# A change to a kernel

A Trainium2 kernel in Tile for eight cores. Each change is traced through the code before it is run; then its result is given, and at the end why.

## The inputs

From the reference program:

~~~python
D_MODEL = 1024
BATCH = 1
SEQ = 512
DEPTH = 1
HEAD_DIM = 64
MOBA_HEADS = 8
NSA_HEADS = 8
NSA_GROUPS = 2
NSA_HPG = NSA_HEADS // NSA_GROUPS
N_HEADS_TOTAL = MOBA_HEADS + NSA_HEADS
MOBA_WIDTH = MOBA_HEADS * HEAD_DIM
NSA_WIDTH = NSA_HEADS * HEAD_DIM
NSA_KV_WIDTH = NSA_GROUPS * HEAD_DIM
MOBA_BLOCK = 256
MOBA_TOPK = 3
CMP_LEN = 32
CMP_STRIDE = 16
CMP_HIDDEN = 256
SEL_BLOCK = 64
SEL_TOPN = 16
WINDOW = 512
NUM_BUCKETS = 32
MAX_DISTANCE = 1024
Q_CHUNK = 64
EPS = 1e-6
NEG = -1e30
BIG = 1e30
SPLIT_SIZES = (MOBA_WIDTH, MOBA_WIDTH, MOBA_WIDTH, MOBA_WIDTH, NSA_WIDTH, NSA_KV_WIDTH, NSA_KV_WIDTH, NSA_KV_WIDTH, NSA_KV_WIDTH, NSA_KV_WIDTH, NSA_KV_WIDTH, 3 * NSA_HEADS, NSA_WIDTH, 2 * D_MODEL)
IN_WIDTH = sum(SPLIT_SIZES)
kernel_name = 'hybrid_moba_nsa_gated_block'
_drawn_inputs = setup_float32
def setup_float32(seed: int = 0) -> dict:
    key = jax.random.key(0)
    ks = jax.random.split(key, 19)
    def normal(k, shape, s):
        return jax.random.normal(k, shape, jnp.float32) * s
    def gain(k, shape):
        return 1.0 + 0.1 * jax.random.normal(k, shape, jnp.float32)
    L = DEPTH
    flat = CMP_LEN * HEAD_DIM
    return {
        'x': normal(ks[0], (BATCH, SEQ, D_MODEL), 1.0),
        'norm_w': gain(ks[1], (L, D_MODEL)),
        'w_in': normal(ks[2], (L, D_MODEL, IN_WIDTH), D_MODEL ** -0.5),
        'q_norm_a': gain(ks[3], (L, HEAD_DIM)),
        'k_norm_a': gain(ks[4], (L, HEAD_DIM)),
        'q_norm_b': gain(ks[5], (L, HEAD_DIM)),
        'k_norm_cmp': gain(ks[6], (L, HEAD_DIM)),
        'k_norm_sel': gain(ks[7], (L, HEAD_DIM)),
        'k_norm_win': gain(ks[8], (L, HEAD_DIM)),
        'cmp_pos_k': normal(ks[9], (L, CMP_LEN, HEAD_DIM), 0.1),
        'cmp_w1_k': normal(ks[10], (L, flat, CMP_HIDDEN), flat ** -0.5),
        'cmp_w2_k': normal(ks[11], (L, CMP_HIDDEN, HEAD_DIM), CMP_HIDDEN ** -0.5),
        'cmp_pos_v': normal(ks[12], (L, CMP_LEN, HEAD_DIM), 0.1),
        'cmp_w1_v': normal(ks[13], (L, flat, CMP_HIDDEN), flat ** -0.5),
        'cmp_w2_v': normal(ks[14], (L, CMP_HIDDEN, HEAD_DIM), CMP_HIDDEN ** -0.5),
        'rel_bias': normal(ks[15], (NUM_BUCKETS, N_HEADS_TOTAL), 0.5),
        'w_branch_a': normal(ks[16], (L, MOBA_WIDTH, D_MODEL), MOBA_WIDTH ** -0.5),
        'w_branch_b': normal(ks[17], (L, NSA_WIDTH, D_MODEL), NSA_WIDTH ** -0.5),
        'w_out': normal(ks[18], (L, D_MODEL, D_MODEL), D_MODEL ** -0.5),
    }
def setup_float32(seed=0):
    import zlib
    import numpy as np
    out = dict(_drawn_inputs(seed))
    spreads = {}
    factors = {'norm_w': 3.103,
     'q_norm_a': 8.0,
     'k_norm_a': 8.0,
     'q_norm_b': 8.0,
     'k_norm_cmp': 8.0,
     'k_norm_sel': 8.0,
     'k_norm_win': 8.0,
     'cmp_pos_k': 8.0,
     'cmp_pos_v': 7.002}
    for name, (base, spread) in spreads.items():
        noise = np.random.default_rng([zlib.crc32(name.encode()), seed]).standard_normal(out[name].shape)
        drawn = base * np.exp(spread * noise) if base else spread * noise
        out[name] = jnp.asarray(drawn.astype(out[name].dtype))
    for name, factor in factors.items():
        out[name] = (out[name] * factor).astype(out[name].dtype)
    return out
def setup_inputs():
    return {k: jnp.asarray(v).astype(jnp.bfloat16) for k, v in setup_float32(0).items()}
~~~

## The kernel

This version passes the check below.

~~~python
import math
import numpy as np
import concourse.bass as bass
from concourse import mybir
from concourse.libnrt import PhysicalAddress, get_dma_mask_from_physical, logical_to_physical_core_id
from concourse.masks import make_identity
BF = mybir.dt.bfloat16
F16 = mybir.dt.float16
F32 = mybir.dt.float32
ALU = mybir.AluOpType
ACTF = mybir.ActivationFunctionType
AX = mybir.AxisListType
GROUPS = [list(range(8))]
EPS = 1e-6
NEG = -1e30
ORDER = """
qk0:T e2:P rsh:P kvs:V rc:P qk1:T sq0:S kvd:V s60:V kv_send:P vz0:T t60:V sq1:S r60:P s61:V t61:V r61:P
parps:T vz1:T qn0:V va1:S sk1:S part:V vd0:V va0:S s81:V th1:S gk:V th0:S vd1:P t81:V qn1:V sk0:S kt0:T
r81:P cw:T th2:S tg0:V zs0:V va3:S qt1:T ke0:V va2:S rb:T qe1:V th3:S loads:V kt1:T cwin:V rbe:S kn1:P
qt0:T zs1:V ch1:T ch0:T ke1:S qe0:V tg1:V s80:V S00:T rv:P S01:T hp0:S nt1:T R00:V hp1:S t80:P R01:V
S02:T hr_send:P E00:S r80:P zt1:T R02:V ne1:S gm1:T c00:V ze1:V E02:S N00:P kn0:V E01:S g0:V c02:V g1:V
N02:P c01:V S20:T S03:T g2:V S23:T gc1:S R20:V nt0:T g3:P R03:V T02:T E20:S N01:P S22:T V02:V gm0:T g4:P
E03:S c20:V R22:V N20:P R23:V gt:S gx1:P E22:S gg:V ne0:V E23:S T01:T c22:V co:T gc0:V T20:T N22:P S10:T
P02:T ck:S V01:S S13:T V20:V c23:V cq:S gx0:P R10:V S21:T P20:T gk1_:S R13:V T00:T T22:T S11:T V00:S
P01:T R21:V V22:S crk:P S12:T vc:P P00:T N23:V gk0_:S zt0:T crp:P R12:V T23:T E21:S g_send:P ckn:P ze0:V
P22:T E12:S V23:V ct:T c21:V c03:V P23:T cke:V E13:S N03:P N21:V cl:T c12:V R11:V T21:T E10:S csc:V N12:P
V21:V T03:T E11:S cmx:V P21:T c10:V c13:V csu:V V03:S N10:P T12:T N13:V c11:V cex:S V12:V T13:T N11:P
crs:V P12:T crc:V V13:S T10:T P03:T crm:V V10:V cnm:V T11:T fa:V cT:T V11:S P13:T cTe:V ya_send:P P11:T
P10:T cP:T fb:V yka:V yb_send:P spin16:T aps1:T aps0:T ykb:V m11:V bps0:T m10:V bps1:T m20:V bps2:T m21:V
bps3:T mT0:V mT1:P m22:V out00:T m23:V mT2:V out01:T mT3:V out02:T out03:T out10:T res0:V out11:T out12:T
out13:T res1:V
"""
def input_shard_spec():
    return {}
def _bucket(dist):
    nf = np.maximum(dist, 16).astype(np.float32)
    large = 16 + (np.log(nf / np.float32(16)) / np.float32(math.log(64)) * np.float32(16)).astype(np.int32)
    return np.where(dist < 16, dist, np.minimum(large, 31))
def _bf16(a):
    import ml_dtypes
    return np.ascontiguousarray(a.astype(ml_dtypes.bfloat16))
def kernel(tc, ins, outs):
    nc = tc.nc
    out = outs[0]
    V, S, P, T = nc.vector, nc.scalar, nc.gpsimd, nc.tensor
    x = ins["x"]
    w_in = ins["w_in"]
    onehot = np.zeros((32, 512), np.float32)
    onehot[_bucket(511 - np.arange(512)), np.arange(512)] = 1.0
    onehot_d = nc.inline_tensor(_bf16(onehot), name="onehot")
    t = np.arange(512)
    cst = np.zeros((128, 128), np.float32)
    cmn = np.where((np.arange(31) * 16 + 31)[None] <= t[:, None], 0.0, NEG).astype(np.float32)
    cst[:, 0:124] = cmn.reshape(4, 128, 31).transpose(1, 0, 2).reshape(128, 124)
    cst[:, 124:128] = (t >= 31).astype(np.float32).reshape(4, 128).T
    cst_d = nc.inline_tensor(cst, name="cst")
    par_np = np.zeros((2, 128, 2), np.float32)
    par_np[0, 0:64] = par_np[1, 64:128] = (0.25, 0.125)
    half_d = nc.inline_tensor(par_np, name="half")
    bias_dram = nc.dram_tensor("bias_scratch", [2, 640], BF)
    with (
        tc.sbuf_pool(name="const", bufs=1) as cp,
        tc.sbuf_pool(name="wts", bufs=1) as wp,
        tc.sbuf_pool(name="act", bufs=1) as ap_,
        tc.sbuf_pool(name="work", bufs=3) as wk,
        tc.sbuf_pool(name="flow", bufs=12) as fl,
        tc.psum_pool(name="mm", bufs=4) as pm,
        tc.psum_pool(name="tp", bufs=2) as pt,
        tc.psum_pool(name="pv", bufs=2) as pv,
        tc.manual_schedule(),
    ):
        xt = ap_.tile([128, 4, 1024], BF, name="xt")
        xr = x[0].rearrange("(k p) c -> p k c", p=128)
        wi = w_in[0].rearrange("(k p) c -> p k c", p=128)
        wkv = wp.tile([128, 8, 128], BF, name="wkv")
        wqk = wp.tile([128, 8, 192], BF, name="wqk")
        wvz = wp.tile([128, 8, 195], BF, name="wvz")
        wgm = wp.tile([128, 8, 256], BF, name="wgm")
        par8 = cp.tile([8, 128], BF, name="par8")
        par = cp.tile([16, 128], BF, name="par")
        nc.sync.dma_start(out=xt[:, 0], in_=xr[:, 0])
        S.dma_start(out=xt[:, 1], in_=xr[:, 1])
        nc.sync.dma_start(out=par8[:], in_=ins["norm_w"][0].rearrange("(k p) -> k p", p=128))
        S.dma_start(out=xt[:, 2], in_=xr[:, 2])
        oh = cp.tile([32, 512], BF, name="oh")
        S.dma_start(out=oh[:], in_=onehot_d[:, :])
        nc.sync.dma_start(out=xt[:, 3], in_=xr[:, 3])
        pid_v = nc.vector.partition_id()
        lv = pid_v % 4
        grp_v = (pid_v // 4) * 4
        fin = ap_.tile([128, 8, 2, 256], BF, name="fin")
        V.memset(fin[:], 0.0)
        mhalf = cp.tile([128, 8], F32, name="mhalf")
        V.memset(mhalf[:], -0.5)
        bsb = cp.tile([2, 640], BF, name="bsb")
        V.memset(bsb[:, 512:640], NEG)
        idb = cp.tile([128, 128], BF, name="idb")
        make_identity(nc, idb[:])
        pid = nc.sync.partition_id()
        nc.sync.dma_start(out=wkv[:], in_=wi[:, :, bass.ds(pid * 128 + 2560, 128)])
        for s, c0 in enumerate((0, 2048, 512)):
            nc.sync.dma_start(out=wqk[:, :, 64 * s : 64 * s + 64], in_=wi[:, :, bass.ds(pid * 64 + c0, 64)])
        pid_p = nc.gpsimd.partition_id()
        relb = cp.tile([32, 2], BF, name="relb")
        rb = ins["rel_bias"].rearrange("b (s h) -> b s h", s=2)
        P.dma_start(out=relb[:], in_=rb[:, :, bass.ds(pid_p, 1)].rearrange("b s h -> b (s h)"))
        kvr = ap_.tile([128, 8, 4, 64], F16, name="kvr")
        hr = ap_.tile([128, 8, 124], F16, name="hr")
        grecv = ap_.tile([128, 8, 2, 64], BF, name="grecv")
        yrecv = ap_.tile([128, 2, 8, 64], BF, name="yrecv")
        all_cm = tc.collective(
            replica_groups=GROUPS, shared_outs=[kvr[:], hr[:], grecv[:], yrecv[:], fin[:]], sems=7
        )
        cc = all_cm.__enter__()
        sem_of = dict(zip(("kv", "hr", "ya", "g", "yb"), cc.sems))
        lj_p = pid_p % 4
        for b, nme in enumerate(("cmp_pos_k", "cmp_pos_v")):
            P.dma_start(out=par[8:16, 64 * b : 64 * b + 64], in_=ins[nme][0, bass.ds(lj_p * 8, 8), :])
        for j, n, nme in (
            (0, 1, "q_norm_a"),
            (1, 3, "q_norm_b"),
            (4, 1, "k_norm_a"),
            (5, 1, "k_norm_sel"),
            (6, 1, "k_norm_win"),
            (7, 1, "k_norm_cmp"),
        ):
            P.dma_start(
                out=par[j : j + n, :].rearrange("o (h d) -> o h d", h=2),
                in_=ins[nme][:, None, :].broadcast_to([n, 2, 64]),
            )
        for s, c0 in enumerate((1024, 1536, 3352)):
            nc.sync.dma_start(out=wvz[:, :, 64 * s : 64 * s + 64], in_=wi[:, :, bass.ds(pid * 64 + c0, 64)])
        nc.sync.dma_start(out=wvz[:, :, 192:195], in_=wi[:, :, bass.ds(pid * 3 + 3328, 3)])
        cstt = cp.tile([128, 128], F32, name="cstt")
        cmask = cstt[:, 0:124].rearrange("p (a b) -> p a b", a=4)
        rowvt = cstt[:, 124:128]
        mk = cp.tile([128, 2], F32, name="mk")
        w1c = wp.tile([128, 8, 256], BF, name="w1c")
        w2c = wp.tile([128, 2, 2, 64], BF, name="w2c")
        ub = cp.tile([128, 2, 512], BF, name="ub")
        wa = wp.tile([128, 4, 1024], BF, name="wa")
        wb = wp.tile([128, 4, 1024], BF, name="wb")
        wout = wp.tile([128, 8, 1024], BF, name="wout")
        xs = wp.tile([128, 512], BF, name="xs")
        hT = ap_.tile([128, 8, 512], F16, name="hT")
        ss = ap_.tile([128, 4], F32, name="ss")
        ms = ap_.tile([128, 4], F32, name="ms")
        rs = ap_.tile([128, 4], F32, name="rs")
        rsh = ap_.tile([128, 4], F32, name="rsh")
        e2 = ap_.tile([128, 4], F32, name="e2")
        nw32 = cp.tile([128, 8], F32, name="nw32")
        idf = cp.tile([128, 128], F16, name="idf")
        def square_dve(i):
            sqj = wk.tile([128, 1024], BF, name="sqj")
            V.tensor_tensor_reduce(sqj[:], xt[:, i], xt[:, i], 1.0, 0.0, ALU.mult, ALU.add, ss[:, i : i + 1])
        def square_act(i):
            sqj = wk.tile([128, 1024], BF, name="sqj")
            S.activation(out=sqj[:], in_=xt[:, i], func=ACTF.Square, accum_out=ss[:, i : i + 1])
        def row_factor(c):
            V.tensor_scalar(ms[:, c], ss[:, c], 1.0 / 1024, EPS, ALU.mult, ALU.add)
            P.tensor_tensor(out=rs[:, c], in0=ms[:, c], in1=mhalf[:, c], op=ALU.pow)
        warm = pv.tile([128, 128], F32, name="pv")
        def warm_up(n):
            for _ in range(n):
                T.matmul(warm[:], lhsT=idb[:], rhs=idb[:], start=True, stop=True)
        warm_up(18)
        square_dve(0)
        square_act(1)
        for i in range(4):
            if i:
                warm_up(4)
            hpa = pm.tile([128, 5, 128], BF, name="mm")
            hpb = pt.tile([128, 3, 128], BF, name="tp")
            for k in range(8):
                T.transpose(hpa[:, k] if k < 5 else hpb[:, k - 5], xt[:, i, 128 * k : 128 * k + 128], idb[:])
            if i == 0:
                nwps = pv.tile([128, 8], BF, name="pv")
                T.transpose(nwps[:], par8[:], idb[0:8, 0:8])
                V.tensor_copy(nw32[:], nwps[:])
            tok = slice(128 * i, 128 * i + 128)
            V.tensor_tensor(
                out=hT[:, 0:5, tok], in0=hpa[:], in1=nw32[:, 0:5, None].broadcast_to([128, 5, 128]), op=ALU.mult
            )
            for k in range(5, 8):
                S.activation(out=hT[:, k, tok], in_=hpb[:, k - 5], func=ACTF.Copy, scale=nw32[:, k : k + 1])
            if i == 1:
                row_factor(slice(0, 2))
        bps = pm.tile([2, 512], F32, name="mm")
        T.matmul(bps[:], lhsT=relb[:], rhs=oh[:], start=True, stop=True)
        square_dve(2)
        square_act(3)
        S.copy(bsb[:, 0:512], bps[:])
        row_factor(slice(2, 4))
        kvps = pv.tile([128, 4, 2, 64], F32, name="pv")
        kvs = ap_.tile([128, 2, 4, 256], F16, name="kvs")
        def send(name, dst, src, shape=None, **pattern):
            recv = sem_of[name]
            inc = cc.remote_dma_broadcast_einops(dst if shape is None else shape, src, remote_sem=recv, **pattern)
            cc.wait_inc(recv, inc, acquire=[dst])
            return cc.last_trigger
        def after(dep, d):
            tc.add_manual_dep(
                d.ins,
                dep.ins.name,
                mybir.DependencyInfo(mybir.DependencyClass.Sync, mybir.DependencyReason.DATA),
                reason="the exchange goes first",
            )
        for i in range(4):
            tok = slice(128 * i, 128 * i + 128)
            for k in range(8):
                T.matmul(kvps[:, i], lhsT=hT[:, k, tok], rhs=wkv[:, k], start=k == 0, stop=k == 7)
        S.copy(idf[:], idb[:])
        for h in range(2):
            nc.sync.dma_start(
                out=ub[:, h],
                in_=bass.AP(bsb.tensor, bsb[h : h + 1, 127:128].offset, [[bsb[:].ap[0][0], 1], [-1, 128], [1, 512]]),
            )
        part = cp.tile([128, 16], F32, name="part")
        posT = part[:, 8:16]
        gk = cp.tile([128, 4], F32, name="gk")
        vall = ap_.tile([128, 4, 2, 64], BF, name="vall")
        zs = ap_.tile([128, 4, 2, 64], F16, name="zs")
        zsT = ap_.tile([128, 2, 512], F16, name="zsT")
        tg = ap_.tile([128, 4, 3], F32, name="tg")
        rv = ap_.tile([128, 4], F32, name="rv")
        qT = ap_.tile([128, 512], F16, name="qT")
        kaT = ap_.tile([64, 512], F16, name="kaT")
        qkn = ap_.tile([128, 4, 3, 64], F16, name="qkn")
        th = ap_.tile([128, 4, 131], F32, name="th")
        sqk = ap_.tile([128, 2, 4, 64], F32, name="sqk")
        s8 = ap_.tile([128, 8], F32, name="s8")
        t8 = ap_.tile([128, 8], F32, name="t8")
        r8 = ap_.tile([128, 8], F32, name="r8")
        kn = ap_.tile([128, 2, 4, 64], F16, name="kn")
        nkT = ap_.tile([128, 2, 512], F16, name="nkT")
        vdup = ap_.tile([128, 2, 4, 2, 64], F16, name="vdup")
        win = ap_.tile([128, 31, 8], F16, name="win")
        hp = ap_.tile([128, 4, 31], F16, name="hp")
        hsum = ap_.tile([128, 2, 124], F32, name="hsum")
        hx = ap_.tile([128, 124], F32, name="hx")
        hu = ap_.tile([128, 124], F32, name="hu")
        hth = ap_.tile([128, 124], F32, name="hth")
        hg = ap_.tile([128, 4, 31], F16, name="hg")
        ckv = ap_.tile([32, 2, 64], F32, name="ckv")
        vcmp = ap_.tile([32, 2, 64], BF, name="vcmp")
        kcs = ap_.tile([32, 64], F32, name="kcs")
        ssk = ap_.tile([32, 1], F32, name="ssk")
        rk = ap_.tile([32, 2], F32, name="rk")
        kcn = ap_.tile([32, 64], F16, name="kcn")
        kcT = ap_.tile([128, 32], F16, name="kcT")
        sc = ap_.tile([128, 4, 31], F32, name="sc")
        mc = ap_.tile([128, 4], F32, name="mc")
        pc = ap_.tile([128, 4, 31], BF, name="pc")
        pcT = ap_.tile([32, 4, 128], BF, name="pcT")
        rsum = ap_.tile([128, 4, 4], F32, name="rsum")
        rinv = ap_.tile([128, 4, 4], F32, name="rinv")
        gsend = ap_.tile([128, 2, 512], BF, name="gsend")
        gcol = ap_.tile([128, 2, 512], F32, name="gcol")
        rcol = ap_.tile([128, 4, 128], BF, name="rcol")
        rrow = ap_.tile([128, 512], F32, name="rrow")
        ysend = ap_.tile([128, 2, 512], BF, name="ysend")
        yk = ap_.tile([128, 2, 4, 64], BF, name="yk")
        live = {}
        count = {}
        step = {}
        def evac(eng, dst, src, scale=None):
            if eng is S:
                if scale is None:
                    S.copy(dst, src)
                else:
                    S.activation(out=dst, in_=src, func=ACTF.Copy, scale=scale)
            elif scale is None:
                eng.tensor_copy(dst, src)
            else:
                eng.tensor_scalar(dst, src, scale, None, ALU.mult)
        def add(name):
            def reg(f):
                step[name] = f
                return f
            return reg
        @add("kvs")
        def _(e):
            V.tensor_tensor(
                out=kvs[:, :, 0].rearrange("p g (t d) -> p g t d", t=4),
                in0=kvps[:].rearrange("p t g d -> p g t d"),
                in1=rs[:, None, :, None].broadcast_to([128, 2, 4, 64]),
                op=ALU.mult,
            )
        @add("kvd")
        def _(e):
            live["kvd"] = e.tensor_copy(kvs[:, :, 1:4], kvs[:, :, 0:1].broadcast_to([128, 2, 3, 256]))
        @add("loads")
        def _(e):
            lj = pid % 4
            for b, nme in enumerate(("cmp_w1_k", "cmp_w1_v")):
                d = nc.sync.dma_start(
                    out=w1c[64 * b : 64 * b + 64],
                    in_=ins[nme][0, bass.ds(lj * 512, 512), :].rearrange("(l d) h -> d l h", d=64),
                )
                if b == 0:
                    after(live["kvd"], d)
            for dst, src in (
                (mk[:], half_d[bass.ds(pid % 2, 1)].rearrange("o p t -> p (o t)")),
                (cstt[:], cst_d[:, :]),
                (w2c[:, 0], ins["cmp_w2_k"][0].rearrange("(a p) d -> p a d", p=128)),
                (w2c[:, 1], ins["cmp_w2_v"][0].rearrange("(a p) d -> p a d", p=128)),
                (wgm[:], wi[:, :, bass.ds(pid * 256 + 3864, 256)]),
                (wa[:, 0:2], ins["w_branch_a"][0].rearrange("(r p) n -> p r n", p=128)[:, 0:2]),
            ):
                nc.sync.dma_start(out=dst, in_=src)
        @add("kv_send")
        def _(e):
            send(
                "kv",
                kvr[:],
                kvs[:].rearrange("p g s f -> p (g s) f"),
                kvr[:].rearrange("p r t d -> p r (t d)"),
                rearrange="R p S f -> S p R f",
            )
        @add("e2")
        def _(e):
            e.tensor_scalar(e2[:], ms[:], EPS, None, ALU.mult)
        @add("rsh")
        def _(e):
            e.tensor_scalar(rsh[:], rs[:], 0.5, None, ALU.mult)
        @add("parps")
        def _(e):
            live["parps"] = pt.tile([128, 16], BF, name="tp")
            T.transpose(live["parps"][:], par[:], idb[0:16, 0:16])
        @add("part")
        def _(e):
            V.tensor_copy(part[:], live["parps"][:])
        @add("gk")
        def _(e):
            V.scalar_tensor_tensor(gk[:], part[:, 0:4], 0.125, part[:, 4:8], ALU.mult, ALU.mult)
        def own(p):
            @add(f"qk{p}")
            def _(e):
                g = pm.tile([128, 2, 256], F32, name="mm")
                for t in range(2):
                    tok = slice(256 * p + 128 * t, 256 * p + 128 * t + 128)
                    for k in range(8):
                        T.matmul(g[:, t, 0:192], lhsT=hT[:, k, tok], rhs=wqk[:, k], start=k == 0, stop=k == 7)
                live["qk", p] = g[:, :, 0:192].rearrange("p t (a d) -> p t a d", d=64)
            @add(f"sq{p}")
            def _(e):
                live["sq", p] = wk.tile([128, 2, 3, 64], F32, name="sq")
                S.activation(out=live["sq", p][:], in_=live["qk", p], func=ACTF.Square)
            @add(f"s6{p}")
            def _(e):
                live["s6", p] = wk.tile([128, 2, 3], F32, name="s6")
                e.tensor_reduce(live["s6", p][:], live["sq", p][:], AX.X, ALU.add)
            @add(f"t6{p}")
            def _(e):
                live["t6", p] = wk.tile([128, 2, 3], F32, name="t6")
                e.scalar_tensor_tensor(
                    live["t6", p][:],
                    live["s6", p][:],
                    1.0 / 64,
                    e2[:, 2 * p : 2 * p + 2, None].broadcast_to([128, 2, 3]),
                    ALU.mult,
                    ALU.add,
                )
            @add(f"r6{p}")
            def _(e):
                live["r6", p] = wk.tile([128, 2, 3], F32, name="r6")
                P.tensor_tensor(
                    out=live["r6", p][:].rearrange("p a b -> p (a b)"),
                    in0=live["t6", p][:].rearrange("p a b -> p (a b)"),
                    in1=mhalf[:, 0:6],
                    op=ALU.pow,
                )
            @add(f"qn{p}")
            def _(e):
                e.tensor_tensor(
                    out=qkn[:, 2 * p : 2 * p + 2],
                    in0=live["qk", p],
                    in1=live["r6", p][:, :, :, None].broadcast_to([128, 2, 3, 64]),
                    op=ALU.mult,
                )
            tok2 = slice(256 * p, 256 * p + 256)
            @add(f"qt{p}")
            def _(e):
                live["qt", p] = pt.tile([128, 2, 128], F16, name="tp")
                for t in range(2):
                    T.transpose(live["qt", p][:, t], qkn[:, 2 * p + t, 0:2], idf[:])
            @add(f"qe{p}")
            def _(e):
                evac(e, qT[:, tok2], live["qt", p][:].rearrange("p a b -> p (a b)"))
            @add(f"kt{p}")
            def _(e):
                live["kt", p] = pt.tile([64, 2, 128], F16, name="tp")
                for t in range(2):
                    T.transpose(live["kt", p][:, t], qkn[:, 2 * p + t, 2], idf[:])
            @add(f"ke{p}")
            def _(e):
                evac(e, kaT[:, tok2], live["kt", p][:].rearrange("p a b -> p (a b)"), gk[0:64, 0:1])
            @add(f"vz{p}")
            def _(e):
                g = pm.tile([128, 2, 256], F32, name="mm")
                live["vz", p] = g
                for t in range(2):
                    tok = slice(256 * p + 128 * t, 256 * p + 128 * t + 128)
                    for k in range(8):
                        T.matmul(g[:, t, 0:195], lhsT=hT[:, k, tok], rhs=wvz[:, k], start=k == 0, stop=k == 7)
            for t in range(2):
                @add(f"th{2 * p + t}")
                def _(e, t=t, i=2 * p + t):
                    S.activation(out=th[:, i], in_=live["vz", p][:, t, 64:195], func=ACTF.Tanh, scale=rsh[:, i : i + 1])
                @add(f"va{2 * p + t}")
                def _(e, t=t, i=2 * p + t):
                    S.activation(
                        out=vall[:, i],
                        in_=live["vz", p][:, t, None, 0:64].broadcast_to([128, 2, 64]),
                        func=ACTF.Copy,
                        scale=rs[:, i : i + 1],
                    )
            @add(f"zs{p}")
            def _(e):
                V.scalar_tensor_tensor(
                    zs[:, 2 * p : 2 * p + 2].rearrange("p t b d -> p t (b d)"),
                    th[:, 2 * p : 2 * p + 2, 0:128],
                    1.0,
                    live["vz", p][:, :, 64:192],
                    ALU.add,
                    ALU.mult,
                )
            @add(f"tg{p}")
            def _(e):
                e.scalar_tensor_tensor(
                    tg[:, 2 * p : 2 * p + 2],
                    th[:, 2 * p : 2 * p + 2, 128:131],
                    1.0,
                    rs[:, 2 * p : 2 * p + 2, None].broadcast_to([128, 2, 3]),
                    ALU.add,
                    ALU.mult,
                )
        own(0)
        own(1)
        def silu_t(b):
            @add(f"zt{b}")
            def _(e):
                live["zt", b] = pt.tile([128, 4, 128], F16, name="tp")
                for i in range(4):
                    for h in range(2):
                        T.transpose(live["zt", b][64 * h : 64 * h + 64, i], zs[:, i, b], idf[:])
            @add(f"ze{b}")
            def _(e):
                evac(e, zsT[:, b], live["zt", b][:].rearrange("p a b -> p (a b)"), mk[:, b : b + 1])
        silu_t(0)
        silu_t(1)
        def received_key(a):
            c = slice(4 * a, 4 * a + 4)
            @add(f"sk{a}")
            def _(e):
                S.activation(out=sqk[:, a], in_=kvr[:, 2 + 2 * a], func=ACTF.Square)
            @add(f"s8{a}")
            def _(e):
                e.tensor_reduce(s8[:, c], sqk[:, a], AX.X, ALU.add)
            @add(f"t8{a}")
            def _(e):
                e.tensor_scalar(t8[:, c], s8[:, c], 1.0 / 64, EPS, ALU.mult, ALU.add)
            @add(f"r8{a}")
            def _(e):
                P.tensor_tensor(out=r8[:, c], in0=t8[:, c], in1=mhalf[:, 0:4], op=ALU.pow)
            @add(f"kn{a}")
            def _(e):
                e.tensor_tensor(
                    out=kn[:, a], in0=kvr[:, 2 + 2 * a], in1=r8[:, c, None].broadcast_to([128, 4, 64]), op=ALU.mult
                )
            @add(f"nt{a}")
            def _(e):
                live["nt", a] = pt.tile([128, 512], F16, name="tp")
                for i in range(4):
                    T.transpose(live["nt", a][64:128, 128 * i : 128 * i + 128], kn[:, a, i], idf[:])
            @add(f"ne{a}")
            def _(e):
                evac(e, nkT[64:128, a], live["nt", a][64:128], gk[64:128, 1 + a : 2 + a])
            @add(f"vd{a}")
            def _(e):
                evac(e, vdup[:, a], kvr[:, 3 + 2 * a][:, :, None, :].broadcast_to([128, 4, 2, 64]))
        received_key(0)
        received_key(1)
        @add("cw")
        def _(e):
            live["cw"] = pm.tile([128, 528], F16, name="mm")
            for i in range(4):
                for b in range(2):
                    T.transpose(live["cw"][64 * b : 64 * b + 64, 128 * i : 128 * i + 128], kvr[:, b, i], idf[:])
        @add("cwin")
        def _(e):
            e.tensor_tensor(
                out=win[:],
                in0=live["cw"][:, bass.ds(lv * 8, 496)].rearrange("p (c l) -> p c l", l=16)[:, :, 0:8],
                in1=posT[:, None, :].broadcast_to([128, 31, 8]),
                op=ALU.add,
            )
        def hidden(b):
            @add(f"ch{b}")
            def _(e):
                live["ch", b] = pm.tile([128, 2, 32], F32, name="mm")
                pb = slice(64 * b, 64 * b + 64)
                for hh in range(2):
                    for l in range(8):
                        T.matmul(
                            live["ch", b][:, hh, 0:31],
                            lhsT=w1c[pb, l, 128 * hh : 128 * hh + 128],
                            rhs=win[pb, :, l],
                            start=l == 0,
                            stop=l == 7,
                        )
            @add(f"hp{b}")
            def _(e):
                evac(e, hp[:, 2 * b : 2 * b + 2], live["ch", b][:, :, 0:31])
        hidden(0)
        hidden(1)
        @add("hr_send")
        def _(e):
            trigger = send("hr", hr[:], hp[:].rearrange("p a c -> p (a c)"), repeat="R p f -> S p R f")
            war = ins["w_branch_a"][0].rearrange("(r p) n -> p r n", p=128)
            after(trigger, nc.sync.dma_start(out=wa[:, 2:4], in_=war[:, 2:4]))
            nc.sync.dma_start(out=wb[:], in_=ins["w_branch_b"][0].rearrange("(r p) n -> p r n", p=128))
            nc.sync.dma_start(out=wout[:], in_=ins["w_out"][0].rearrange("(r p) n -> p r n", p=128))
            for h in range(2):
                nc.sync.dma_start(
                    out=xs[64 * h : 64 * h + 64, :], in_=x[0, bass.ds(pid * 64, 64), 512 * h : 512 * h + 512]
                )
        @add("g0")
        def _(e):
            e.tensor_tensor(
                out=hsum[:], in0=hr[:, bass.ds(grp_v, 2), :], in1=hr[:, bass.ds(grp_v + 2, 2), :], op=ALU.add
            )
        @add("g1")
        def _(e):
            e.tensor_tensor(out=hx[:], in0=hsum[:, 0], in1=hsum[:, 1], op=ALU.add)
        @add("g2")
        def _(e):
            e.tensor_tensor(out=hu[:], in0=hx[:], in1=hx[:], op=ALU.mult)
        @add("g3")
        def _(e):
            e.tensor_scalar(hu[:], hu[:], 0.044715, 1.0, ALU.mult, ALU.add)
        @add("g4")
        def _(e):
            e.tensor_tensor(out=hu[:], in0=hu[:], in1=hx[:], op=ALU.mult)
        @add("gt")
        def _(e):
            S.activation(out=hth[:], in_=hu[:], func=ACTF.Tanh, scale=math.sqrt(2.0 / math.pi))
        @add("gg")
        def _(e):
            e.scalar_tensor_tensor(hg[:].rearrange("p a c -> p (a c)"), hth[:], 1.0, hx[:], ALU.add, ALU.mult)
        @add("co")
        def _(e):
            live["co"] = pm.tile([32, 2, 64], F32, name="mm")
            for b in range(2):
                for hh in range(2):
                    T.matmul(live["co"][0:31, b], lhsT=hg[:, 2 * b + hh], rhs=w2c[:, b, hh], start=hh == 0, stop=hh == 1)
        @add("ck")
        def _(e):
            S.activation(out=ckv[0:31], in_=live["co"][0:31], func=ACTF.Copy, scale=0.5)
        @add("cq")
        def _(e):
            S.activation(out=kcs[0:31], in_=ckv[0:31, 0], func=ACTF.Square, accum_out=ssk[0:31])
        @add("vc")
        def _(e):
            evac(e, vcmp[0:31], ckv[0:31, 1, None, :].broadcast_to([31, 2, 64]))
        @add("crk")
        def _(e):
            e.tensor_scalar(rk[0:31, 0:1], ssk[0:31], 1.0 / 64, EPS, ALU.mult, ALU.add)
        @add("crp")
        def _(e):
            P.tensor_tensor(out=rk[0:31, 1:2], in0=rk[0:31, 0:1], in1=mhalf[0:31, 0:1], op=ALU.pow)
        @add("ckn")
        def _(e):
            e.tensor_scalar(kcn[0:31], ckv[0:31, 0], rk[0:31, 1:2], None, ALU.mult)
        @add("ct")
        def _(e):
            live["ct"] = pt.tile([128, 32], F16, name="tp")
            T.transpose(live["ct"][64:128, 0:31], kcn[0:31], idf[0:31, 0:31])
        @add("cke")
        def _(e):
            evac(e, kcT[64:128, 0:31], live["ct"][64:128, 0:31], gk[64:128, 3:4])
        @add("cl")
        def _(e):
            live["cl"] = pm.tile([128, 4, 32], F32, name="mm")
            for i in range(4):
                T.matmul(
                    live["cl"][:, i, 0:31],
                    lhsT=qT[64:128, 128 * i : 128 * i + 128],
                    rhs=kcT[64:128, 0:31],
                    start=True,
                    stop=True,
                )
        @add("csc")
        def _(e):
            e.tensor_tensor(out=sc[:], in0=live["cl"][:, :, 0:31], in1=cmask, op=ALU.add)
        @add("cmx")
        def _(e):
            e.tensor_reduce(mc[:], sc[:], AX.X, ALU.max)
        @add("csu")
        def _(e):
            e.tensor_tensor(out=sc[:], in0=sc[:], in1=mc[:, :, None].broadcast_to([128, 4, 31]), op=ALU.subtract)
        @add("cex")
        def _(e):
            S.activation(out=pc[:], in_=sc[:], func=ACTF.Exp)
        @add("crs")
        def _(e):
            e.tensor_reduce(rsum[:, :, 3], pc[:], AX.X, ALU.add)
        @add("rv")
        def _(e):
            e.tensor_tensor(out=rv[:], in0=rowvt, in1=tg[:, :, 0], op=ALU.mult)
        @add("crc")
        def _(e):
            e.reciprocal(rinv[:, :, 3], rsum[:, :, 3])
        @add("crm")
        def _(e):
            e.tensor_tensor(out=rinv[:, :, 3], in0=rinv[:, :, 3], in1=rv[:], op=ALU.mult)
        @add("cnm")
        def _(e):
            e.tensor_tensor(out=pc[:], in0=pc[:], in1=rinv[:, :, 3:4].broadcast_to([128, 4, 31]), op=ALU.mult)
        @add("cT")
        def _(e):
            live["cT"] = pt.tile([32, 4, 128], BF, name="tp")
            for i in range(4):
                T.transpose(live["cT"][0:31, i], pc[:, i], idb[:])
        @add("cTe")
        def _(e):
            evac(e, pcT[0:31], live["cT"][0:31])
        def accumulate(b, i, lhsT, rhs):
            key = min(b, 1)
            if ("o", key) not in live:
                live["o", key] = pv.tile([128, 512], F32, name="pv")
            total = 10 if key == 0 else 24
            n = count[key] = count.get(key, 0) + 1
            T.matmul(
                live["o", key][:, 128 * i : 128 * i + 128], lhsT=lhsT, rhs=rhs, start=n == 1, stop=n == total
            )
        @add("cP")
        def _(e):
            for i in range(4):
                accumulate(1, i, vcmp[0:31].rearrange("p h d -> p (h d)"), pcT[0:31, i])
        def attend(b, i):
            n = 128 * (i + 1)
            k = f"{b}{i}"
            @add("S" + k)
            def _(e):
                q, kk = (qT[0:64], kaT[:, 0:n]) if b == 0 else (qT[64:128], nkT[64:128, b - 1, 0:n])
                live["S", b, i] = pm.tile([128, 512], F32, name="mm")
                T.matmul(
                    live["S", b, i][:, 0:n], lhsT=q[:, 128 * i : 128 * i + 128], rhs=kk, start=True, stop=True
                )
            @add("R" + k)
            def _(e):
                live["sb", b, i] = fl.tile([128, 512], F32, name="sb")
                live["nm", b, i] = fl.tile([128, 1], F32, name="nm")
                V.tensor_tensor_reduce(
                    live["sb", b, i][:, 0:n],
                    live["S", b, i][:, 0:n],
                    ub[:, min(b, 1), 384 - 128 * i : 512],
                    -1.0,
                    3e38,
                    ALU.add,
                    ALU.min,
                    live["nm", b, i][:],
                )
            @add("E" + k)
            def _(e):
                live["pr", b, i] = fl.tile([128, 512], BF, name="pr")
                S.activation(
                    out=live["pr", b, i][:, 0:n],
                    in_=live["sb", b, i][:, 0:n],
                    func=ACTF.Exp,
                    bias=live["nm", b, i][:],
                    scale=-1.0,
                    accum_out=rsum[:, i, b : b + 1],
                )
            @add("c" + k)
            def _(e):
                e.reciprocal(rinv[:, i, b : b + 1], rsum[:, i, b : b + 1])
            @add("N" + k)
            def _(e):
                pr = live["pr", b, i]
                factor = rs[:, i : i + 1] if b == 0 else tg[:, i, b : b + 1]
                e.tensor_scalar(pr[:, 0:n], pr[:, 0:n], rinv[:, i, b : b + 1], factor, ALU.mult, ALU.mult)
            @add("T" + k)
            def _(e):
                live["T", b, i] = pt.tile([128, 4, 128], BF, name="tp")
                for j in range(i + 1):
                    T.transpose(live["T", b, i][:, j], live["pr", b, i][:, 128 * j : 128 * j + 128], idb[:])
            @add("V" + k)
            def _(e):
                live["pT", b, i] = fl.tile([128, 4, 128], BF, name="pT")
                evac(e, live["pT", b, i][:, 0 : i + 1], live["T", b, i][:, 0 : i + 1])
            @add("P" + k)
            def _(e):
                vv = vall if b == 0 else vdup[:, b - 1]
                for j in range(i + 1):
                    accumulate(b, i, vv[:, j].rearrange("p h d -> p (h d)"), live["pT", b, i][:, j])
        for b in range(3):
            for i in range(4):
                attend(b, i)
        @add("fa")
        def _(e):
            V.tensor_tensor(out=ysend[:, 0], in0=live["o", 0][:], in1=zsT[:, 0], op=ALU.mult)
        @add("fb")
        def _(e):
            V.tensor_tensor(out=ysend[:, 1], in0=live["o", 1][:], in1=zsT[:, 1], op=ALU.mult)
        def exchange_y(name, b):
            @add(name + "_send")
            def _(e):
                send(name, yrecv[:, b], ysend[:, b], rearrange="R p (S t) -> S p R t")
        exchange_y("ya", 0)
        exchange_y("yb", 1)
        @add("rc")
        def _(e):
            P.tensor_copy(rcol[:], rs[:, :, None].broadcast_to([128, 4, 128]))
        @add("rb")
        def _(e):
            live["rb"] = pm.tile([128, 512], F32, name="mm")
            for i in range(4):
                T.matmul(live["rb"][:, 128 * i : 128 * i + 128], lhsT=rcol[:, i], rhs=idb[:], start=True, stop=True)
        @add("rbe")
        def _(e):
            evac(e, rrow[:], live["rb"][:])
        def gate(a):
            @add(f"gm{a}")
            def _(e):
                live["gm", a] = pm.tile([128, 512], F32, name="mm")
                for k in range(8):
                    T.matmul(
                        live["gm", a][:], lhsT=wgm[:, k, 128 * a : 128 * a + 128], rhs=hT[:, k], start=k == 0, stop=k == 7
                    )
            @add(f"gc{a}")
            def _(e):
                evac(e, gcol[:, a], live["gm", a][:])
            @add(f"gx{a}")
            def _(e):
                e.tensor_tensor(out=gcol[:, a], in0=gcol[:, a], in1=rrow[:], op=ALU.mult)
            @add(f"gk{a}_")
            def _(e):
                S.activation(out=gsend[:, a], in_=gcol[:, a], func=ACTF.Tanh, scale=0.5)
        gate(0)
        gate(1)
        @add("g_send")
        def _(e):
            send("g", grecv[:], gsend[:], rearrange="R p a (S t) -> S p R a t")
        gv = grecv[:].rearrange("p r a t -> p (r a) t")
        xsv = xs[:].rearrange("p (c n) -> p c n", c=2)
        fin_sems = cc.sems[5:7]
        m1 = ap_.tile([128, 8, 64], F32, name="m1")
        m2 = ap_.tile([128, 8, 64], F32, name="m2")
        mT = ap_.tile([128, 8, 64], BF, name="mT")
        res = ap_.tile([128, 2, 256], BF, name="res")
        def spin(n):
            if "warm" not in live:
                live["warm"] = pv.tile([128, 128], F32, name="pv")
            for _ in range(n):
                T.matmul(live["warm"][:], lhsT=idb[:], rhs=idb[:], start=True, stop=True)
        def pairs(b):
            @add("yk" + "ab"[b])
            def _(e):
                V.tensor_tensor(out=yk[:, b], in0=yrecv[:, b, 0:8:2], in1=yrecv[:, b, 1:8:2], op=ALU.add)
        pairs(0)
        pairs(1)
        def branch(name, w, b, ns):
            @add(name)
            def _(e):
                live[name] = pm.tile([128, len(ns), 64], F32, name="mm")
                for n in ns:
                    for r in range(4):
                        T.matmul(
                            live[name][:, n - ns[0]],
                            lhsT=w[:, r, 128 * n : 128 * n + 128],
                            rhs=yk[:, b, r],
                            start=r == 0,
                            stop=r == 3,
                        )
        def merge(q):
            h, qs = q // 2, slice(2 * q, 2 * q + 2)
            if q % 2 == 0:
                branch(f"aps{h}", wa, 0, range(4 * h, 4 * h + 4))
                @add(f"m1{h}")
                def _(e):
                    hs = slice(4 * h, 4 * h + 4)
                    V.scalar_tensor_tensor(m1[:, hs], gv[:, hs], 1.0, live[f"aps{h}"][:], ALU.add, ALU.mult)
            branch(f"bps{q}", wb, 1, range(2 * q, 2 * q + 2))
            @add(f"m2{q}")
            def _(e):
                V.scalar_tensor_tensor(
                    m2[:, qs], gv[:, 8 + 2 * q : 10 + 2 * q], 1.0, live[f"bps{q}"][:], ALU.add, ALU.mult
                )
            @add(f"mT{q}")
            def _(e):
                e.tensor_tensor(out=mT[:, qs], in0=m1[:, qs], in1=m2[:, qs], op=ALU.add)
        for q in range(4):
            merge(q)
        def out_columns(c):
            def part(q):
                @add(f"out{c}{q}")
                def _(e):
                    if q == 0:
                        live["out", c] = pt.tile([128, 256], F32, name="tp")
                    for r in range(2 * q, 2 * q + 2):
                        for h in range(2):
                            T.matmul(
                                live["out", c][64 * h : 64 * h + 64],
                                lhsT=mT[:, r],
                                rhs=wout[:, r, 512 * h + 256 * c : 512 * h + 256 * c + 256],
                                start=r == 0,
                                stop=r == 7,
                            )
            for q in range(4):
                part(q)
            @add(f"res{c}")
            def _(e):
                V.tensor_tensor(out=res[:, c], in0=live["out", c][:], in1=xsv[:, c], op=ALU.add)
        out_columns(0)
        out_columns(1)
        print("STEP","START","-",nc.get_next_instruction_name())
        engine = {"V": V, "S": S, "P": P, "T": T}
        for item in ORDER.split():
            name, _, e = item.partition(":")
            if name.startswith("spin"):
                spin(int(name[4:]))
            else:
                step[name](engine[e]); print("STEP", name, e, nc.get_next_instruction_name())
        for arm in tc.SwitchCoreId([mybir.EngineType.Pool]):
            node = arm.node_id_4
            base = arm.logical - arm.logical % 8
            phys = [logical_to_physical_core_id(base + r, node) for r in range(8)]
            mine = arm.logical % 8
            to = PhysicalAddress.from_phys(phys[0], node_id=node)
            for c in range(2):
                cc.remote_dma(
                    fin[:, mine, c],
                    res[:, c],
                    remote_sem=fin_sems[c],
                    pid=to.pnc,
                    routing_id=to.rid,
                    dma_engine_mask=get_dma_mask_from_physical(phys[mine], phys[0]),
                )
            if mine == 0:
                total = sum(get_dma_mask_from_physical(p, phys[0]).bit_count() for p in phys)
                for c in range(2):
                    cc.wait_inc(fin_sems[c], total, acquire=[fin[:, :, c]])
        all_cm.__exit__(None, None, None)
        outv = out[0].rearrange("(r t) (h c n) -> h c t r n", t=64, h=2, c=2)
        for c in range(2):
            for h, q in enumerate((nc.sync, S)):
                q.dma_start(out=outv[h, c], in_=fin[64 * h : 64 * h + 64, :, c])
~~~

## The check

Each version is built for the chip and then run in the instruction-level simulator with its race detector on. The run must end, and the outputs must be finite and agree with the reference within bounds. A version can fail by a data race, a semaphore race, a deadlock, NaN or inf, wrong values, a read of memory that it has not written, or a refusal by the build. The simulator fills memory that was never written with NaN and refuses most reads of bytes that still belong to an earlier tile. Tile gives a tile its slot at its first write; tiles of one tag take their slots in the order in which the code first writes them, while other ready work may be reordered; a deadlock over slots is found when the kernel is built.

## Change 1, to the kernel above

~~~diff
--- before.py
+++ after.py
@@ -14,21 +14,21 @@
 EPS = 1e-6
 NEG = -1e30
 ORDER = """
-qk0:T e2:P rsh:P kvs:V rc:P qk1:T sq0:S kvd:V s60:V kv_send:P vz0:T t60:V sq1:S r60:P s61:V t61:V r61:P
-parps:T vz1:T qn0:V va1:S sk1:S part:V vd0:V va0:S s81:V th1:S gk:V th0:S vd1:P t81:V qn1:V sk0:S kt0:T
-r81:P cw:T th2:S tg0:V zs0:V va3:S qt1:T ke0:V va2:S rb:T qe1:V th3:S loads:V kt1:T cwin:V rbe:S kn1:P
-qt0:T zs1:V ch1:T ch0:T ke1:S qe0:V tg1:V s80:V S00:T rv:P S01:T hp0:S nt1:T R00:V hp1:S t80:P R01:V
-S02:T hr_send:P E00:S r80:P zt1:T R02:V ne1:S gm1:T c00:V ze1:V E02:S N00:P kn0:V E01:S g0:V c02:V g1:V
-N02:P c01:V S20:T S03:T g2:V S23:T gc1:S R20:V nt0:T g3:P R03:V T02:T E20:S N01:P S22:T V02:V gm0:T g4:P
-E03:S c20:V R22:V N20:P R23:V gt:S gx1:P E22:S gg:V ne0:V E23:S T01:T c22:V co:T gc0:V T20:T N22:P S10:T
-P02:T ck:S V01:S S13:T V20:V c23:V cq:S gx0:P R10:V S21:T P20:T gk1_:S R13:V T00:T T22:T S11:T V00:S
-P01:T R21:V V22:S crk:P S12:T vc:P P00:T N23:V gk0_:S zt0:T crp:P R12:V T23:T E21:S g_send:P ckn:P ze0:V
-P22:T E12:S V23:V ct:T c21:V c03:V P23:T cke:V E13:S N03:P N21:V cl:T c12:V R11:V T21:T E10:S csc:V N12:P
-V21:V T03:T E11:S cmx:V P21:T c10:V c13:V csu:V V03:S N10:P T12:T N13:V c11:V cex:S V12:V T13:T N11:P
-crs:V P12:T crc:V V13:S T10:T P03:T crm:V V10:V cnm:V T11:T fa:V cT:T V11:S P13:T cTe:V ya_send:P P11:T
-P10:T cP:T fb:V yka:V yb_send:P spin16:T aps1:T aps0:T ykb:V m11:V bps0:T m10:V bps1:T m20:V bps2:T m21:V
-bps3:T mT0:V mT1:P m22:V out00:T m23:V mT2:V out01:T mT3:V out02:T out03:T out10:T res0:V out11:T out12:T
-out13:T res1:V
+rc:P e2:V kvs:V kvd:V qk0:T rsh:P qk1:T sq0:S kv_send:P vz0:T parps:T s60:V t60:V r60:P sq1:S s61:V t61:V
+part:V va0:S sk0:S sk1:S vz1:T r61:P th1:S qn0:V gk:V qt0:T kt0:T s80:V va1:S cw:T s81:V th0:S t80:P
+th2:S qn1:V qe0:V zs0:V ke0:S cwin:V qt1:T t81:V S00:T kt1:T qe1:V r80:P th3:S va2:S R00:V va3:S ch1:T
+ke1:S tg0:V ch0:T zs1:V S01:T kn0:P hp1:S hp0:S R01:V E00:S E01:S nt0:T S03:T ne0:V zt1:T ze1:S S02:T
+r81:P hr_send:P R03:V S12:T c01:V tg1:V R02:V kn1:P vd1:P S13:T c00:V N01:P nt1:T g0:V g1:V vd0:P E03:S
+R12:V rv:V gm0:T S11:T T01:T E02:S c02:V ne1:S S21:T R13:V zt0:T E12:S S10:T c03:V R11:V g2:P V01:S g3:P
+g4:P S22:T gt:S c12:V N02:P T02:T gc0:S R21:V E11:S gg:V co:T ck:S N12:P R10:V E10:S S20:T ze0:V cq:S
+R22:V R20:V S23:T R23:V c10:V T12:T E22:S V02:V N03:P N00:P crk:P c22:V E20:S crp:P N22:P V12:V E23:S
+ckn:V gm1:T N10:V ct:T c11:V c20:V cke:V T03:T P12:T c23:V cl:T N20:P T00:T V03:V csc:V E13:S rb:T V00:S
+E21:S T10:T cmx:V V10:V csu:V P02:T T22:T c13:V V22:V P01:T cex:S N11:P N23:P c21:V T11:T N13:P P03:T
+V11:V T20:T crs:V P10:T P00:T V20:V T23:T gc1:S crc:V fa:V crm:P P20:T T13:T cnm:V rbe:S N21:P V23:S
+P11:T P22:T V13:S vc:S cT:T P23:T gx0:V T21:T P13:T cTe:V ya_send:P gx1:P cP:T gk0_:S V21:V P21:T fb:V
+gk1_:S g_send:P yb_send:P yka:V spin16:T aps0:T loads:V aps1:T ykb:V m10:V bps0:T bps1:T m11:V m20:V
+bps2:T m21:V bps3:T mT0:V m22:V m23:V mT1:P mT2:V out00:T out01:T mT3:V out02:T out03:T out10:T out11:T
+res0:V out12:T out13:T res1:V
 """
 def input_shard_spec():
     return {}
@@ -266,13 +266,11 @@
         def evac(eng, dst, src, scale=None):
             if eng is S:
                 if scale is None:
-                    S.copy(dst, src)
-                else:
-                    S.activation(out=dst, in_=src, func=ACTF.Copy, scale=scale)
-            elif scale is None:
-                eng.tensor_copy(dst, src)
-            else:
-                eng.tensor_scalar(dst, src, scale, None, ALU.mult)
+                    return S.copy(dst, src)
+                return S.activation(out=dst, in_=src, func=ACTF.Copy, scale=scale)
+            if scale is None:
+                return eng.tensor_copy(dst, src)
+            return eng.tensor_scalar(dst, src, scale, None, ALU.mult)
         def add(name):
             def reg(f):
                 step[name] = f
@@ -511,14 +509,16 @@
                         )
             @add(f"hp{b}")
             def _(e):
-                evac(e, hp[:, 2 * b : 2 * b + 2], live["ch", b][:, :, 0:31])
+                live["hp", b] = evac(e, hp[:, 2 * b : 2 * b + 2], live["ch", b][:, :, 0:31])
         hidden(0)
         hidden(1)
         @add("hr_send")
         def _(e):
-            trigger = send("hr", hr[:], hp[:].rearrange("p a c -> p (a c)"), repeat="R p f -> S p R f")
+            send("hr", hr[:], hp[:].rearrange("p a c -> p (a c)"), repeat="R p f -> S p R f")
             war = ins["w_branch_a"][0].rearrange("(r p) n -> p r n", p=128)
-            after(trigger, nc.sync.dma_start(out=wa[:, 2:4], in_=war[:, 2:4]))
+            d = nc.sync.dma_start(out=wa[:, 2:4], in_=war[:, 2:4])
+            for b in range(2):
+                after(live["hp", b], d)
             nc.sync.dma_start(out=wb[:], in_=ins["w_branch_b"][0].rearrange("(r p) n -> p r n", p=128))
             nc.sync.dma_start(out=wout[:], in_=ins["w_out"][0].rearrange("(r p) n -> p r n", p=128))
             for h in range(2):
~~~

### Trace

1. The diff, hunk by hunk.
 - `ORDER` is rewritten. It alters the issue order on all engines, and with it the first-write order of tags `mm`, `tp`, `pv`, `sb`, `nm`, `pr`, `pT`. Several steps change engine (`e2:V`, `vd0:P`, `vd1:P`, `vc:S`, `hp1:S`, `ckn:V` and others). `loads:V` goes from just after `th3:S` to between `aps0:T` and `aps1:T`.
 - `evac` now returns its instruction.
 - `hp{b}` stores that instruction in `live["hp", b]`.
 - `hr_send` no longer uses the trigger. The `wa[:, 2:4]` DMA takes a dependency on the two `hp` instructions instead.

2. The `evac` and `hp` hunks. Could `after(live["hp", b], d)` meet a missing key? The new order has `hp1:S hp0:S`, then later `r81:P hr_send:P`, so both keys exist. `S.copy(dst, src)` is returned as the dependency source, in the same manner as `live["kvd"] = e.tensor_copy(...)`. The dependency points from an earlier instruction to a later DMA, so it makes no cycle. Closed.

3. Engine legality of the moved steps. The Trainium skill's PSUM page says that GpSimd cannot touch PSUM. The steps tagged P that do arithmetic or copies are `rc`, `rsh`, `r60`, `r61`, `t80`, `r80`, `r81`, `kn0`, `kn1`, `vd0`, `vd1`, `N..`, `g2` to `g4`, `crk`, `crp`, `crm`, `gx1`, `mT1`. Their operands are `rs`, `kvr`, `pr`, `hx`, `hu`, `ssk`, `rk`, `rinv`, `gcol`, `m1` and `m2`, all SBUF tiles. `vd` reads `kvr[:, 3 + 2 * a]`, which is SBUF. No P step names a PSUM tile.

4. Tag `mm`, four slots. Does any first write come before a release that lies behind it?
 - First trips: `qk0`, `qk1`, `vz0`, `vz1` fill four; `qn0:V` reads `qk0` last; `cw:T` follows it, with `qk1`, `vz0`, `vz1`, `cw` live.
 - Next, `qn1`, `zs0` and `cwin` end three of them before `S00:T`. At `ch0` the live tiles are `vz1`, `ch1`, `ch0`; at `S01`, after `zs1`, they are `ch1`, `ch0`, `S01`.
 - Middle: at `S21` the live ones are `S13`, `gm0`, `S11`, `S21`, four. `R13` precedes `S10`, `R11` precedes `S22`, and `gc0` and `R21` precede `co`.
 - Last: `gm1`, then `cl`, with `csc` before `rb`; `gc1` and `rbe` precede `aps0`. `m10` precedes `bps0`, and `m11` and `m20` precede `bps2`.
 Never more than four are live, so this tag gives no deadlock.

5. Tags `tp` and `pv`, two slots each.
 - `tp`: `parps` ends at `part`; `qt0`, `kt0` end at `qe0`, `ke0` before `qt1`; `qt1`, `kt1` end at `qe1`, `ke1` before `nt0`. Then `ne0` precedes `zt1`, `ze1` precedes `nt1`, `ne1` comes before `zt0`, `V01` before `T02`, and `ze0` before `T12`. Later `V02` and `V12` come before `ct`, `cke` before `T03`, `V03` before `T10`, `V11` before `T20`, `V20` before `T23`, and `V23`, `V13` before `cT` and `T21`. At most two are live.
 - `pv`: the two accumulators are read by `fa` and `fb` before `spin16` first writes the new `warm` tile. No cycle.

6. Chains of produced SBUF data. `part` comes before `gk` and before `cwin`, which reads `posT`. `gk` comes before `ke0`. `kn0`, `nt0`, `ne0` precede `S12`; `kn1`, `nt1`, `ne1` precede `S21`. `tg0` and `tg1` precede `rv`. `gx0` and `gx1` follow `rbe`, and `g_send` follows both `gk0_` and `gk1_`. `vc` precedes `cP`. These hold.

7. The moved `loads` step. Its body holds the printed writes of six tiles: `out=w1c[64 * b : 64 * b + 64]`, `mk[:]`, `cstt[:]`, both halves of `w2c`, `wgm[:]` and `wa[:, 0:2]`. The question is whether any step before it in the list reads them. The list reads `va3:S ch1:T` early, and `loads:V` only appears in `spin16:T aps0:T loads:V aps1:T`.

8. `ch1`, run by hand. With b = 1, `pb` is 64:128. The first trip, hh = 0 and l = 0, loads `lhsT=w1c[pb, l, 128 * hh : 128 * hh + 128]`, that is `w1c[64:128, 0, 0:128]`. A middle trip, hh = 0 and l = 4, reads `w1c[64:128, 4, 0:128]`; the last, hh = 1 and l = 7, reads `w1c[64:128, 7, 128:256]`. Does something else write `w1c` first? Its only other lines are the declaration `w1c = wp.tile([128, 8, 256], BF, name="w1c")`, which writes nothing, and the reads in `hidden`. No memset and no other DMA names it.

9. Can the scheduler put the DMA ahead of `ch1`? The loop `for item in ORDER.split()` calls `step[name](engine[e])` in list order, so the DMA is not traced when the matmul is. A dependency found from access history has no earlier write to attach to. The later write instead becomes a write after a read and must follow the matmul. The tile also has no slot yet, as the slot comes at the first write. So the matmul reads bytes that nothing has written, on any schedule.

10. Remaining places, briefly. `ze1` reads `mk[:, 1:2]`, `rv` reads `rowvt` in `cstt`, `gm0` reads `wgm`, `co` reads `w2c`, `csc` reads `cmask`, and `aps0` reads `wa[:, 0]` and `wa[:, 1]`. All precede `loads`, so the same fault repeats on every tile of that step. `wa[:, 2:4]` is written in `hr_send`, ahead of `aps0`.

11. Weighing. Slots, engines and the new dependency hold; the misplaced `loads` does not. The first fault met is `ch1` reading `w1c` without a previous write, certain on every schedule. Were the read let through, NaN would spread from it, but the unwritten read comes first. The forecast is a failure by a read of never-written memory.

Verdict before the run: it reads memory that it has not written, or goes out of bounds (chance of passing: 2 in 100).

### Result

The version read memory that it had not written, or went out of bounds.

~~~text
concourse.bass_interp.WorkerFailure: Worker process crashed during simulation: 1 (exit code 1), 2 (exit code 1), 3 (exit code 1), 4 (exit code 1), 6 (exit code 1), 7 (exit code 1), 8 (exit code 1)
Worker 1 raised RuntimeError: Attempt to read data for sbuf tensor w1c_178 (id: 25) accessed memory that's uninitialized
(The other workers' errors are in this exception's `raised`, and on stderr.)
~~~

## Trying a fix

Steps 8 to 10 found this fault. The message's `w1c` is the tile whose only writes stand in `loads`, which `ORDER` now lists after `ch1:T`. The repair lists `loads:V` after `th3:S`, ahead of `ch1` and of every reader of `mk`, `cstt`, `w2c`, `wgm` and `wa[:, 0:2]`.

~~~diff
--- before.py
+++ after.py
@@ -17,5 +17,5 @@
 rc:P e2:V kvs:V kvd:V qk0:T rsh:P qk1:T sq0:S kv_send:P vz0:T parps:T s60:V t60:V r60:P sq1:S s61:V t61:V
 part:V va0:S sk0:S sk1:S vz1:T r61:P th1:S qn0:V gk:V qt0:T kt0:T s80:V va1:S cw:T s81:V th0:S t80:P
-th2:S qn1:V qe0:V zs0:V ke0:S cwin:V qt1:T t81:V S00:T kt1:T qe1:V r80:P th3:S va2:S R00:V va3:S ch1:T
+th2:S qn1:V qe0:V zs0:V ke0:S cwin:V qt1:T t81:V S00:T kt1:T qe1:V r80:P th3:S loads:V va2:S R00:V va3:S ch1:T
 ke1:S tg0:V ch0:T zs1:V S01:T kn0:P hp1:S hp0:S R01:V E00:S E01:S nt0:T S03:T ne0:V zt1:T ze1:S S02:T
 r81:P hr_send:P R03:V S12:T c01:V tg1:V R02:V kn1:P vd1:P S13:T c00:V N01:P nt1:T g0:V g1:V vd0:P E03:S
@@ -27,5 +27,5 @@
 V11:V T20:T crs:V P10:T P00:T V20:V T23:T gc1:S crc:V fa:V crm:P P20:T T13:T cnm:V rbe:S N21:P V23:S
 P11:T P22:T V13:S vc:S cT:T P23:T gx0:V T21:T P13:T cTe:V ya_send:P gx1:P cP:T gk0_:S V21:V P21:T fb:V
-gk1_:S g_send:P yb_send:P yka:V spin16:T aps0:T loads:V aps1:T ykb:V m10:V bps0:T bps1:T m11:V m20:V
+gk1_:S g_send:P yb_send:P yka:V spin16:T aps0:T aps1:T ykb:V m10:V bps0:T bps1:T m11:V m20:V
 bps2:T m21:V bps3:T mT0:V m22:V m23:V mT1:P mT2:V out00:T out01:T mT3:V out02:T out03:T out10:T out11:T
 res0:V out12:T out13:T res1:V
~~~

All six tiles written in `loads` now get their writes before `ch1`, `ze1`, `rv`, `gm0`, `co`, `csc` and `aps0` are listed. `kvd` precedes the step, so `live["kvd"]` exists. On the sync queue the `w1c` loads stand ahead of the `wa[:, 2:4]` load that waits for `hp`, so there is no cycle. No tile or slot is added. The remaining risk is a fault in the reshuffled order that the early stop hid. Chance of passing: 88 in 100.

The patched version passed the check.

The run confirms that listing `loads:V` after `th3:S` cures the fault; the patched version was not run on a chip. The first of the two edits lists `loads:V` early, and the second takes the late entry out. Only the late position of `loads` is given up. The rest of the new order, the returns of `evac` and the `hp` dependency stay, passed together with the patch. The code shows no other place to mend.

## Why change 1 failed

The rule comes from the code's tracing order and from the check's statement that a version fails by a read of memory that it has not written: the loop calls `step[name](engine[e])` in list order, so a load traced later can only be ordered after the read. The first passing kernel was protected by `th3:S loads:V`, ahead of `ch1:T ch0:T`. A chip would compute wrong values (not run): the matmuls come before the load and do not wait for it, so their products use leftover SBUF bytes.

The trace in hindsight. Steps 8 and 9 decided it, with step 7 naming the right question. A false item: step 1, "Several steps change engine (`e2:V`, `vd0:P`, `vd1:P`, `vc:S`, `hp1:S`, `ckn:V` and others)". The first passing list already has `vd1:P` and `hp1:S`; the other four do change. Step 3's `N..` takes in `N10`, which the list runs as `N10:V`, and its operand list leaves out `s8`, `t8` and others, yet its conclusion holds. Step 9's "has no slot yet" is not confirmed by the message. Step 10 is right that `ze1`, `rv`, `gm0`, `co`, `csc` and `aps0` repeat the fault; the patched version has none of them, since `loads` now precedes all. The pass also bears out steps 4 and 5, that no tag deadlocks over its slots, and step 2, that the new `hp` dependency makes no cycle.

To carry over. When a reordered issue list moves a step that makes the first writes of some tiles, list each of those tiles and find the first listed reader of each; every reader must come after it, since a later write gives an earlier read nothing to wait for.
